# Token-mixing layer: pooling branch, gated linear attention, output projection, residual layer norm

A Trainium2 kernel in Tile, and a series of changes to it. Each change is traced through the code, then its result is given.

The kernel runs one layer over 1,024 prompt tokens and 64 sample tokens: split-precision projections on TensorE, a causal pooling branch, gated linear attention over eight prompt chunks and one sample chunk, then the output projection with residual and layer norm. `Body.emit` is traced twice, as a fast pass that multiplies exponentiated decays into `K` and `Q`, and as a safe pass under `tc.If(v == 1)` that runs when `emit_flag` finds a decay too small. From `i == 4` on, the projection groups are interleaved with queued `gla` and `side` steps. Pools open and close as stacks on the two sides of SBUF; a tile takes its slot at its first write, and waits generated from the recorded accesses order the engines. By the Trainium skill's page "SBUF — State Buffer", about 208 KiB per partition are usable; the safe pass holds 195.1 KiB when `pt` opens and needs 11.6 KiB more for `pt`.

## The inputs

The reference program's inputs, by name, type and shape:

~~~text
x_prompt: float32 [1, 1024, 1024]
x_sample: float32 [8, 8, 1024]
state_pool: float32 [1, 8, 15, 512]
state_gla: float32 [1, 8, 4, 64, 128]
w_in: float32 [1, 1024, 2576]
w_pool_map: float32 [1, 4, 128, 128]
pool_scale: float32 [1, 512]
w_gla_a2: float32 [1, 16, 256]
b_gla_a: float32 [1, 256]
gla_norm_g: float32 [1, 512]
w_out: float32 [1, 1024, 1024]
ln_g: float32 [1, 1024]
ln_b: float32 [1, 1024]
~~~

## The kernel

This version passes the check below.

~~~python
from contextlib import ExitStack
import concourse.bass as bass
import concourse.tile as tile
from concourse import mybir
from concourse._compat import with_exitstack
F32 = mybir.dt.float32
FR = mybir.dt.float32r
I32 = mybir.dt.int32
ALU = mybir.AluOpType
AF = mybir.ActivationFunctionType
AX = mybir.AxisListType
PSUM = bass.MemoryType.PSUM
D = 1024
NP = 1024
NS = 64
NT = NP + NS
CH = [(0, 384), (384, 384), (768, 320)]
NB = 8
HIST = 15
SEG = 8
ALPHA = 2.0 ** 0.25
LN_EPS = 1e-5
RMS_EPS = 1e-6
TAU = 16.0
LIMIT = 60.0
EXT2 = HIST + 256 + NB * (HIST + SEG)
EXP_LN = "natural_log_exp_and_others"
def chunk_of(tok):
    for i, (o, n) in enumerate(CH):
        if o <= tok < o + n:
            return i, tok - o
    raise ValueError(tok)
class Body:
    def __init__(self, tc, io, flag, safe):
        self.tc, self.nc, self.io, self.flag, self.safe = tc, tc.nc, io, flag, safe
        self.u = "s" if safe else "f"
        self.side = []
    def pool(self, name, bufs=1, side="left", space=None):
        kw = {"space": space} if space is not None else {"side": side}
        cm = self.tc.tile_pool(name=f"{name}{self.u}", bufs=bufs, **kw)
        p = cm.__enter__()
        self.cms[name] = cm
        return p
    def close(self, name):
        self.cms.pop(name).__exit__(None, None, None)
    def split(self, hi, lo, raw):
        self.nc.scalar.activation(hi.bitcast(FR), raw, AF.Copy)
        self.nc.vector.tensor_tensor(lo.bitcast(FR), raw, hi, op=ALU.subtract)
    def mm3(self, ps, ahi, alo, bhi, blo, first, last):
        nc = self.nc
        nc.tensor.matmul(ps, ahi.bitcast(FR), bhi.bitcast(FR), start=first, stop=False)
        nc.tensor.matmul(ps, ahi.bitcast(FR), blo.bitcast(FR), start=False, stop=False)
        nc.tensor.matmul(ps, alo.bitcast(FR), bhi.bitcast(FR), start=False, stop=last)
    def run_side(self, n=1):
        for _ in range(n):
            if not self.side:
                return
            self.side.pop(0)()
    def emit(self):
        self.cms = {}
        tc, nc, io, safe = self.tc, self.nc, self.io, self.safe
        const = self.pool("const")
        hlp = self.pool("hl", 3)
        rawp = self.pool("raw", 2)
        vmp = self.pool("vm", 10)
        xp = self.pool("xc", 1, "right")
        psp = self.pool("psp", 2, space=PSUM)
        psg = self.pool("psg", 6, space=PSUM)
        self.psp, self.psg, self.vmp, self.hlp, self.xp = psp, psg, vmp, hlp, xp
        ident = const.tile([128, 128], F32, name="ident")
        mask = const.tile([128, 128], F32, name="mask")
        smask = const.tile([NS, NS], F32, name="smask")
        bmask = const.tile([NS, NB], F32, name="bmask")
        wmap = const.tile([128, 2, 4, 128], F32, name="wmap")
        hist = const.tile([128, 4, NB, HIST], F32, name="hist")
        corr = const.tile([128, 4, 16], F32, name="corr")
        vecs = const.tile([128, 10], F32, name="vecs")
        wa2 = const.tile([16, 256], F32, name="wa2")
        eps = const.tile([128, 2], F32, name="eps")
        dec = const.tile([128, 2, 16], F32, name="dec")
        npool = const.tile([128, 4, 9, HIST], F32, name="npool")
        self.ident, self.mask, self.smask, self.bmask, self.dec = ident, mask, smask, bmask, dec
        self.eps, self.wmap, self.hist, self.corr, self.npool = eps, wmap, hist, corr, npool
        self.scale, self.norm, self.bias = vecs[:, 0:4], vecs[:, 4:8], vecs[:, 8:10]
        self.ones = const.tile([128, 128], F32, name="ones")
        ones = self.ones
        if safe:
            self.B = self.pool("bs").tile([128, 2, NT], F32, name="Bs")
        ep = self.pool("ep", 1)
        et = self.pool("et", 2)
        wmr = ep.tile([128, 4, 128], F32, name="wmr")
        onesf = ep.tile([128, 128], F32, name="onesf")
        wvp = self.pool("wv", 1, "right")
        xt = [xp.tile([128, 2, 8, CH[i][1]], F32, tag=f"xc{i}", name=f"xc{i}") for i in range(3)]
        wv = [wvp.tile([128, 2, 8, 264], F32, name=f"wv{i}") for i in range(2)]
        raws = {}
        def load_piece(what, i, k0, step):
            n = 264 if what == "v" else CH[i][1]
            if what == "v":
                t = rawp.tile([128, 4, n], F32, tag="raw", name="raw")
            else:
                t = hlp.tile([128, 4, n], F32, tag="hl", name="hl")
            for k in range(0, 4, step):
                src = io["wv"][i, :, k0 + k:k0 + k + step] if what == "v" else io[f"xt{i}"][:, k0 + k:k0 + k + step]
                nc.sync.dma_start(t[:, k:k + step], src)
            raws[what, i, k0] = t
        def split_piece(what, i, k0, step):
            t = raws.pop((what, i, k0))
            dst = wv[i] if what == "v" else xt[i]
            for k in range(0, 4, step):
                self.split(dst[:, 0, k0 + k:k0 + k + step], dst[:, 1, k0 + k:k0 + k + step], t[:, k:k + step])
        load_piece("v", 0, 0, 2)
        load_piece("x", 0, 0, 2)
        load_piece("v", 0, 4, 2)
        load_piece("x", 0, 4, 2)
        load_piece("x", 1, 0, 4)
        for t, nm in ((vecs, "vecs"), (wa2, "w_a2"), (ident, "ident"), (mask, "mask"), (smask, "smask"),
                      (bmask, "bmask"), (onesf, "ones"), (wmr, "w_map"), (hist, "hist"), (corr, "corr")):
            nc.gpsimd.dma_start(t, io[nm])
        rst = ep.tile([128, 384], F32, name="rst")
        rst2 = ep.tile([128, 320], F32, name="rst2")
        nc.gpsimd.dma_start(rst, io["rst"])
        nc.gpsimd.dma_start(rst2, io["rst2"])
        nc.gpsimd.memset(eps[:, 0:1], RMS_EPS)
        nc.gpsimd.memset(eps[:, 1:2], LN_EPS)
        nc.scalar.preload_act_table_set(EXP_LN)
        order = [("k", 0), ("k", 1), ("q", 0), ("q", 1)]
        order += [("u", g) for g in range(4)] + [("gp", g) for g in range(4)] + [("gg", g) for g in range(4)]
        base = {"u": 0, "gp": 4, "q": 8, "k": 10, "gg": 12}
        wt = {}
        def load_w(i):
            if i < 16:
                t = rawp.tile([128, 8, 128], F32, tag="raw", name="raw")
                nc.sync.dma_start(t, io["wm"][base[order[i][0]] + order[i][1]])
            else:
                t = rawp.tile([128, 1024], F32, tag="raw", name="raw")
                nc.sync.dma_start(t, io["w_out"][i - 16])
            raws["w", i] = t
        def split_w(i):
            t = hlp.tile([128, 2, 8, 128] if i < 16 else [128, 2, 1024], F32, tag="hl", name="hl")
            self.split(t[:, 0], t[:, 1], raws.pop(("w", i)))
            wt[i] = t
        self.v = {}
        fat = {}
        EQ = EK = None
        if not safe:
            EQ = ep.tile([128, 2, NT], F32, name="EQ")
            EK = ep.tile([128, 2, NT], F32, name="EK")
        tiles = [(0, 0, 128), (0, 128, 128), (0, 256, 128), (1, 0, 128), (1, 128, 128), (1, 256, 128),
                 (2, 0, 128), (2, 128, 128), (2, 256, 64)]
        def v_group(t, half):
            c, o, n = tiles[t]
            ps = psp.tile([128, 512], F32, tag="p", name="psv")
            for k in range(8):
                self.mm3(ps[:n, :264], xt[c][:, 0, k, o:o + n], xt[c][:, 1, k, o:o + n],
                         wv[half][:, 0, k], wv[half][:, 1, k], k == 0, k == 7)
            if half == 0:
                self.v[t] = vmp.tile([128, 4, 128], F32, tag="vm", name="vm")
                fat[t] = et.tile([128, 16], F32, tag="fa", bufs=4, name="fa")
            nc.scalar.activation(self.v[t][:n, 2 * half:2 * half + 2], ps[:n, :256], AF.Copy)
            nc.vector.tensor_copy(fat[t][:n, 8 * half:8 * half + 8], ps[:n, 256:264])
        def g_steps(c):
            o, n = CH[c]
            st = {}
            def s1():
                ps = psg.tile([16, 512], F32, tag="g", name="psfa")
                for t in range(3 * c, 3 * c + 3):
                    _, to, tn = tiles[t]
                    nc.tensor.transpose(ps[:, to:to + tn], fat[t][:tn], ident[:tn, :tn])
                st["fa"] = et.tile([16, 384], F32, tag="faT", name="faT")
                nc.vector.tensor_copy(st["fa"][:, :n], ps[:, :n])
            def s2(p):
                ps = psg.tile([128, 512], F32, tag="g", name="psgl")
                nc.tensor.matmul(ps[:, :n], wa2[:, p * 128:(p + 1) * 128], st["fa"][:, :n], start=True, stop=True)
                ab = et.tile([128, 384], F32, tag="ab", name="ab")
                mn = et.tile([128, 384], F32, tag="mn", name="mn")
                bb = et.tile([128, 384], F32, tag="bb", name="bb")
                b = self.bias[:, p:p + 1]
                nc.scalar.activation(ab[:, :n], ps[:, :n], AF.Abs, bias=b)
                nc.vector.tensor_scalar(mn[:, :n], ps[:, :n], b, 0.0, op0=ALU.add, op1=ALU.min)
                nc.scalar.activation(ab[:, :n], ab[:, :n], AF.Exp, scale=-1.0)
                nc.scalar.activation(ab[:, :n], ab[:, :n], AF.Ln, bias=1.0)
                nc.vector.tensor_tensor(mn[:, :n], mn[:, :n], ab[:, :n], op=ALU.subtract)
                dst = self.B[:, p, o:o + n] if safe else bb[:, :n]
                nc.vector.tensor_tensor_scan(dst, (rst if c < 2 else rst2)[:, :n], mn[:, :n], 0.0,
                                             op0=ALU.mult, op1=ALU.add)
                if not safe:
                    nc.vector.tensor_scalar(dst, dst, -LIMIT * TAU, None, op0=ALU.max)
                    nc.scalar.activation(EQ[:, p, o:o + n], dst, AF.Exp, scale=1.0 / TAU)
                    nc.scalar.activation(EK[:, p, o:o + n], dst, AF.Exp, scale=-1.0 / TAU)
            def s3():
                for i in range(3):
                    if c < 2:
                        e = o + 128 * i + 127
                        if safe:
                            nc.scalar.activation(dec[:, :, 3 * c + i], self.B[:, :, e], AF.Exp, scale=1.0 / TAU)
                        else:
                            nc.vector.tensor_copy(dec[:, :, 3 * c + i], EQ[:, :, e])
                src = self.B if safe else EQ
                if c == 2:
                    parts = [(dec[:, :, 6:8], src[:, :, 895:1024:128]), (dec[:, :, 8:16], src[:, :, 1031:NT:8])]
                    for d, s in parts:
                        if safe:
                            nc.scalar.activation(d, s, AF.Exp, scale=1.0 / TAU)
                        else:
                            nc.vector.tensor_copy(d, s)
            return [s1, lambda: s2(0), lambda: s2(1), s3]
        split_piece("v", 0, 0, 2)
        split_piece("x", 0, 0, 2)
        load_piece("v", 1, 0, 4)
        load_piece("x", 1, 4, 4)
        split_piece("v", 0, 4, 2)
        split_piece("x", 0, 4, 2)
        load_piece("v", 1, 4, 4)
        load_piece("x", 2, 0, 4)
        later = {
            (0, 0, 0): [("s", "v", 1, 0), ("s", "x", 1, 0)],
            (0, 0, 1): [("l", "x", 2, 4), ("s", "v", 1, 4)],
            (0, 1, 0): [("s", "x", 1, 4), ("w", 0)],
            (0, 1, 1): [("s", "x", 2, 0), ("w", 1)],
            (1, 0, 0): [("s", "x", 2, 4)],
            (2, 1, 0): [("sw", 0), ("w", 2)],
        }
        for c in range(3):
            for half in range(2):
                for i, t in enumerate(range(3 * c, 3 * c + 3)):
                    v_group(t, half)
                    for op in later.get((c, half, i), ()):
                        if op[0] == "s":
                            split_piece(*op[1:], 4)
                        elif op[0] == "l":
                            load_piece(*op[1:], 4)
                        elif op[0] == "w":
                            load_w(op[1])
                        else:
                            split_w(op[1])
                    if i != 0:
                        self.run_side()
            self.side += g_steps(c)
        self.close("wv")
        if not safe:
            self.side.append(self.emit_flag)
        kq = self.pool("kq", 1, "right")
        self.K = kq.tile([128, 2, NT], F32, name="K")
        self.Q = kq.tile([128, 2, NT], F32, name="Q")
        self.poolst = {}
        def group(i, c):
            kind, m = order[i]
            o, n = CH[c]
            ps = psp.tile([128, 512], F32, tag="p", name="psm")
            for k in range(8):
                self.mm3(ps[:, :n], wt[i][:, 0, k], wt[i][:, 1, k], xt[c][:, 0, k], xt[c][:, 1, k], k == 0, k == 7)
            src = ps[:, :n]
            if kind == "k":
                if safe:
                    nc.vector.tensor_copy(self.K[:, m, o:o + n], src)
                else:
                    nc.vector.tensor_tensor(self.K[:, m, o:o + n], src, EK[:, m, o:o + n], op=ALU.mult)
            elif kind == "q":
                if safe:
                    nc.vector.tensor_scalar(self.Q[:, m, o:o + n], src, 0.125, None, op0=ALU.mult)
                else:
                    nc.vector.scalar_tensor_tensor(self.Q[:, m, o:o + n], src, 0.125, EQ[:, m, o:o + n],
                                                   op0=ALU.mult, op1=ALU.mult)
            elif kind == "u":
                self.side += self.pool_steps(m, c, src)
            elif kind == "gp":
                sg = self.sgp.tile([128, 384], F32, tag="sg", name="sg")
                nc.scalar.activation(sg[:, :n], src, AF.Silu)
                pm = self.pmix[:, m, o:o + n]
                nc.vector.tensor_tensor(pm, pm, sg[:, :n], op=ALU.mult)
            else:
                sg = self.sgp.tile([128, 384], F32, tag="sg", name="sg")
                nc.scalar.activation(sg[:, :n], src, AF.Silu)
                for t in range(3 * c, 3 * c + 3):
                    _, to, tn = tiles[t]
                    pg = self.v[t][:, m, :tn]
                    nc.vector.scalar_tensor_tensor(pg, sg[:, to:to + tn], self.norm[:, m:m + 1], pg,
                                                   op0=ALU.mult, op1=ALU.mult)
        def unit(i, per_group):
            for c in range(3):
                group(i, c)
                if c == 0:
                    split_w(i + 1)
                    load_w(i + 3)
                self.run_side(per_group)
        for i in range(4):
            unit(i, 2)
        self.run_side(99)
        self.split(wmap[:, 0], wmap[:, 1], wmr)
        nc.scalar.activation(ones.bitcast(FR), onesf, AF.Copy)
        self.close("et")
        self.close("ep")
        pmp = self.pool("pm", 1)
        self.sgp = self.pool("sg", 1 if safe else 2)
        self.pmix = pmp.tile([128, 4, NT], F32, name="pmix")
        self.glp = self.pool("gl", 1)
        self.ptp = self.pool("pt", 2, "right")
        self.S = None
        gla = []
        for c in list(range(8)) + [8]:
            gla += self.gla_steps(c)
        self.gla_q = gla
        def gstep(n):
            for _ in range(n):
                if gla:
                    gla.pop(0)()
        total = len(gla)
        ngroups = 24
        done = 0
        for i in range(4, 16):
            if i == 14:
                assert not gla
                self.run_side(99)
                nc.gpsimd.dma_start(io["o_npool"], npool)
                for name in ["gl", "pt", "kq"]:
                    self.close(name)
                lnp = self.pool("ln", 1)
                lng = lnp.tile([128, 2, D], F32, name="lng")
                nc.gpsimd.dma_start(lng[:, 0], io["ln_g"].partition_broadcast(128))
                nc.gpsimd.dma_start(lng[:, 1], io["ln_b"].partition_broadcast(128))
            for c in range(3):
                gi = (i - 4) * 3 + c
                group(i, c)
                if c == 0:
                    split_w(i + 1)
                    load_w(i + 3)
                if c == 1 and i == 15:
                    split_w(17)
                want = min(total, (gi + 1) * total // ngroups + 1)
                self.run_side(2)
                while done < want:
                    gstep(1)
                    done += 1
        split_w(18)
        wo_a = xp.tile([128, 3, 2, 1024], F32, tag="xc0", name="wo_a")
        wo_b = xp.tile([128, 2, 2, 1024], F32, tag="xc1", name="wo_b")
        wo = {k: wt[16 + k] for k in range(3)}
        wraw = {}
        for k in range(3, 8):
            wo[k] = wo_a[:, k - 3] if k < 6 else wo_b[:, k - 6]
            wraw[k] = (lnp.tile([128, D], F32, tag="hh", bufs=3, name="wr") if k < 6
                       else rawp.tile([128, D], F32, tag="raw", name="wr"))
            nc.sync.dma_start(wraw[k], io["w_out"][k])
        mixt = {}
        xres = {}
        def load_res(t):
            n = tiles[t][2]
            xres[t] = lnp.tile([128, D], F32, tag="xr", bufs=2, name="xr")
            nc.sync.dma_start(xres[t][:n], io["x"][t * 128:t * 128 + n])
        def split_mix(t):
            n = tiles[t][2]
            m = lnp.tile([128, 8, 2, n], F32, tag="mx", bufs=2, name="mx")
            for h, src in ((0, self.pmix[:, :, t * 128:t * 128 + n]), (1, self.v[t][:, :, :n])):
                hi, lo = m[:, 4 * h:4 * h + 4, 0], m[:, 4 * h:4 * h + 4, 1]
                nc.scalar.activation(hi.bitcast(FR), src, AF.Copy)
                nc.vector.tensor_tensor(lo.bitcast(FR), src, hi, op=ALU.subtract)
            mixt[t] = m
        def out_tile(t):
            n = tiles[t][2]
            m = mixt.pop(t)
            ps = [psp.tile([128, 512], F32, tag="p", name="pso0"), psg.tile([128, 512], F32, tag="g", name="pso1")]
            for k in range(8):
                for h in range(2):
                    w = wo[k][:, :, h * 512:(h + 1) * 512]
                    if n == 128:
                        self.mm3(ps[h], m[:, k, 0], m[:, k, 1], w[:, 0], w[:, 1], k == 0, k == 7)
                    else:
                        both = (ps[h], m[:, k].rearrange("p a t -> p (a t)").bitcast(FR), w[:, 0].bitcast(FR))
                        rest = (ps[h][:n], m[:, k, 0].bitcast(FR), w[:, 1].bitcast(FR))
                        if k == 0:
                            nc.tensor.matmul(*both, start=True, stop=False)
                            nc.tensor.matmul(*rest, start=False, stop=False)
                        else:
                            nc.tensor.matmul(*rest, start=False, stop=False)
                            nc.tensor.matmul(*both, start=False, stop=k == 7)
            hh = lnp.tile([128, D], F32, tag="hh", bufs=3, name="hh")
            x = xres.pop(t)
            st = lnp.tile([128, 2, 6], F32, tag="st", bufs=2, name="st")
            if n < 128:
                lo = lnp.tile([NS, D], F32, name="lores")
                for h in range(2):
                    nc.scalar.activation(lo[:, h * 512:(h + 1) * 512], ps[h][64:128], AF.Copy)
                nc.vector.scalar_tensor_tensor(x[:n], x[:n], ALPHA, lo, op0=ALU.mult, op1=ALU.add)
            for h in range(2):
                s = slice(h * 512, (h + 1) * 512)
                nc.vector.scalar_tensor_tensor(hh[:n, s], x[:n, s], ALPHA if n == 128 else 1.0, ps[h][:n],
                                               op0=ALU.mult, op1=ALU.add)
                nc.vector.bn_stats(st[:n, h], hh[:n, s])
            mv = lnp.tile([128, 4], F32, tag="mv", bufs=2, name="mv")
            nc.vector.bn_aggr(mv[:n, 0:2], st[:n])
            nc.scalar.activation(mv[:n, 2:3], mv[:n, 1:2], AF.Ln, bias=eps[:n, 1:2])
            nc.scalar.activation(mv[:n, 3:4], mv[:n, 2:3], AF.Exp, scale=-0.5)
            nc.vector.tensor_scalar(hh[:n], hh[:n], mv[:n, 0:1], mv[:n, 3:4], op0=ALU.subtract, op1=ALU.mult)
            eng = nc.gpsimd if t < 7 else nc.vector
            eng.tensor_tensor(hh[:n], hh[:n], lng[:n, 0], op=ALU.mult)
            eng.tensor_tensor(hh[:n], hh[:n], lng[:n, 1], op=ALU.add)
            nc.sync.dma_start(io["o_y"][t * 128:t * 128 + n], hh[:n])
        load_res(0)
        load_res(1)
        split_mix(0)
        for k in range(3, 8):
            self.split(wo[k][:, 0], wo[k][:, 1], wraw[k])
        nc.scalar.preload_act_table_set(EXP_LN)
        for t in range(9):
            if t + 1 < 9:
                split_mix(t + 1)
            out_tile(t)
            if t + 2 < 9:
                load_res(t + 2)
        for name in ["ln", "sg", "pm"]:
            self.close(name)
        if safe:
            self.close("bs")
        for name in ["vm", "raw", "hl", "const", "xc", "psg", "psp"]:
            self.close(name)
    def emit_flag(self):
        nc = self.nc
        mn = self.flag.tile([128, 1], F32, name="mn1")
        nc.vector.tensor_reduce(mn, self.dec, axis=AX.XY, op=ALU.min)
        ps = self.psg.tile([1, 512], F32, tag="g", name="psfl")
        nc.tensor.transpose(ps[:, :128], mn, self.ident)
        m2 = self.flag.tile([1, 2], F32, name="m2")
        nc.vector.tensor_reduce(m2[:, 0:1], ps[:, :128], axis=AX.X, op=ALU.min)
        nc.vector.tensor_scalar(m2[:, 1:2], m2[:, 0:1], FLAG_MIN, None, op0=ALU.is_lt)
        self.flag_i = self.flag.tile([1, 1], I32, name="flag_i")
        nc.vector.tensor_copy(self.flag_i, m2[:, 1:2])
    def pool_steps(self, g, c, src):
        nc, pt = self.nc, self.ptp
        o, n = CH[c]
        w = 2 ** (g + 1)
        width = HIST + n if c < 2 else EXT2
        ue = pt.tile([128, EXT2], F32, tag="ue", bufs=2, name="ue")
        np_ = n if c < 2 else 256
        prev = self.poolst.get(g)
        if prev is None:
            nc.gpsimd.memset(ue[:, :HIST], 0.0)
        else:
            nc.vector.tensor_copy(ue[:, :HIST], prev[:, 384:384 + HIST])
        self.poolst[g] = ue
        nc.scalar.activation(ue[:, HIST:HIST + np_], src[:, :np_], AF.Copy)
        segs = None
        if c == 2:
            segs = ue[:, HIST + 256:].rearrange("p (b s) -> p b s", b=NB)
            nc.scalar.activation(segs[:, :, HIST:], src[:, np_:].rearrange("p (b s) -> p b s", b=NB), AF.Copy)
            nc.gpsimd.tensor_copy(segs[:, :, :HIST], self.hist[:, g])
            nc.gpsimd.tensor_copy(self.npool[:, g, 0], ue[:, 256:256 + HIST])
            nc.gpsimd.tensor_copy(self.npool[:, g, 1:], segs[:, :, SEG:])
        cur = ue
        for s in range(g + 1):
            d = 2 ** s
            nxt = pt.tile([128, EXT2], F32, tag="ws", bufs=2, name="ws")
            lo = 2 * d - 1
            nc.vector.tensor_tensor(nxt[:, lo:width], cur[:, lo:width], cur[:, lo - d:width - d], op=ALU.add)
            cur = nxt
        if c == 0:
            nc.vector.tensor_tensor(cur[:, HIST:HIST + 16], cur[:, HIST:HIST + 16], self.corr[:, g], op=ALU.mult)
        hl = pt.tile([128, 2, 384], F32, tag="pdhl", bufs=1 if self.safe else 2, name="pdhl")
        pd = pt.tile([128, 384], F32, tag="pd", bufs=1, name="pd")
        nc.vector.scalar_tensor_tensor(pd[:, :np_], cur[:, HIST:HIST + np_], 1.0 / w, ue[:, HIST:HIST + np_],
                                       op0=ALU.mult, op1=ALU.subtract)
        if c == 2:
            cs = cur[:, HIST + 256:EXT2].rearrange("p (b s) -> p b s", b=NB)
            nc.vector.scalar_tensor_tensor(pd[:, np_:n].rearrange("p (b s) -> p b s", b=NB), cs[:, :, HIST:],
                                           1.0 / w, segs[:, :, HIST:], op0=ALU.mult, op1=ALU.subtract)
        self.split(hl[:, 0, :n], hl[:, 1, :n], pd[:, :n])
        def step():
            ps = self.psg.tile([128, 512], F32, tag="g", name="psmap")
            self.mm3(ps[:, :n], self.wmap[:, 0, g], self.wmap[:, 1, g], hl[:, 0, :n], hl[:, 1, :n], True, True)
            nc.scalar.activation(self.pmix[:, g, o:o + n], ps[:, :n], AF.Copy, scale=self.scale[:, g:g + 1])
        return [lambda: None, step]
    def gla_steps(self, c):
        nc, gl = self.nc, self.glp
        sample = c == 8
        t0, n = (128 * c, 128) if not sample else (NP, NS)
        K, Q = self.K[:, :, t0:t0 + n], self.Q[:, :, t0:t0 + n]
        msk = self.smask if sample else self.mask
        st = {}
        rows = [slice(0, 64), slice(64, 128)]
        def g_tile(name):
            return self.psg.tile([128, 512], F32, tag="g", name=name)
        def s1():
            Kst, Qi = K, Q
            am = gl.tile([128, 4, 128], F32, tag="am", bufs=1 if self.safe else 2, name="am")
            st["am"] = am
            if self.safe:
                Kst, Qi = self.safe_scores(c, am, t0, n, sample)
            st["Qi"] = Qi
            pk = g_tile("pskt")
            for p in range(2):
                nc.tensor.transpose(pk[:n, p * 128:(p + 1) * 128], Kst[:, p], self.ident)
            if not self.safe:
                pa = [g_tile("psa0"), g_tile("psa1")]
                for h in range(4):
                    r, p = rows[h % 2], h // 2
                    nc.tensor.matmul(pa[h % 2][:n, p * n:(p + 1) * n], K[r, p], Q[r, p], start=True, stop=True)
            kt = gl.tile([128, 256], F32, tag="kt", bufs=1 if self.safe else 2, name="kt")
            nc.scalar.activation(kt[:n], pk[:n, :256], AF.Copy)
            st["kt"] = kt
            if not self.safe:
                for e in range(2):
                    nc.vector.tensor_tensor(am[:n, e::2, :n], pa[e][:n, :2 * n].rearrange("s (p t) -> s p t", p=2),
                                            msk[:n, :n].unsqueeze(1).broadcast_to([n, 2, n]), op=ALU.mult)
            if sample:
                s0 = self.hlp.tile([128, 2, NB, 128], F32, tag="hl", name="s0")
                nc.sync.dma_start(s0, self.io["s0"])
                st["s0"] = s0
                qb = gl.tile([128, 2, NB, 2, SEG], F32, name="qb")
                nc.gpsimd.memset(qb, 0.0)
                for p in range(2):
                    for h in range(2):
                        nc.vector.tensor_copy(qb[rows[h], p, :, h, :],
                                              Qi[rows[h], p].rearrange("k (b s) -> k b s", b=NB))
                st["qb"] = qb
        def s2():
            v, am, kt = self.v[c], st["am"], st["kt"]
            if not sample:
                pp = g_tile("psp_")
                for h in range(4):
                    p = h // 2
                    nc.tensor.matmul(pp[rows[h % 2], p * 128:(p + 1) * 128], kt[:, h * 64:(h + 1) * 64], v[:, h],
                                     start=True, stop=True)
                po = [g_tile("pso0"), g_tile("pso1")]
                for h in range(4):
                    p, r = h // 2, rows[h % 2]
                    dst = po[h % 2][:, p * 128:(p + 1) * 128]
                    if c > 0:
                        nc.tensor.matmul(dst, self.S[r, p], st["Qi"][r, p], start=True, stop=False)
                    nc.tensor.matmul(dst, v[:, h], am[:, h], start=c == 0, stop=True)
                sn = self.S if self.safe and c > 0 else gl.tile([128, 2, 128], F32, tag="S", bufs=1 if self.safe else 2, name="S")
                ppv = pp[:, :256].rearrange("k (p v) -> k p v", p=2)
                db = self.dec[:, :, c:c + 1].broadcast_to([128, 2, 128])
                if c == 0:
                    if self.safe:
                        nc.vector.tensor_copy(sn, ppv)
                    else:
                        nc.vector.tensor_tensor(sn, ppv, db, op=ALU.mult)
                elif self.safe:
                    nc.vector.tensor_tensor(sn, self.S, db, op=ALU.mult)
                    nc.vector.tensor_tensor(sn, sn, ppv, op=ALU.add)
                else:
                    nc.vector.tensor_tensor(sn, ppv, self.S, op=ALU.add)
                    nc.vector.tensor_tensor(sn, sn, db, op=ALU.mult)
                self.S = sn
                if c == 7:
                    nc.gpsimd.dma_start(self.io["o_sp"], sn)
            else:
                po = g_tile("pso_")
                pov = po[:, :256].rearrange("v (p b h s) -> v p b h s", p=2, b=NB, h=2)
                for p in range(2):
                    for b in range(NB):
                        o = p * 128 + b * 16
                        nc.tensor.matmul(po[:, o:o + 16], st["s0"][:, p, b],
                                         st["qb"][:, p, b].rearrange("k h s -> k (h s)"),
                                         start=p == 0 and b == 0, stop=False)
                for h in range(4):
                    nc.tensor.matmul(pov[:, h // 2, :, h % 2], v[:n, h],
                                     am[:n, h, :n].rearrange("s (b t) -> s b t", b=NB), start=False, stop=h == 3)
            st["po"] = po
            nn = 4 * n
            hl = gl.tile([128, 2, 512], F32, tag="sqhl", bufs=1, name="sqhl")
            sq = gl.tile([128, 512], F32, tag="sq", bufs=1, name="sq")
            if sample:
                nc.scalar.activation(sq[:, :nn], po[:, :nn], AF.Square)
            else:
                for e in range(2):
                    nc.scalar.activation(sq[:, e * 256:(e + 1) * 256], po[e][:, :256], AF.Square)
            self.split(hl[:, 0, :nn], hl[:, 1, :nn], sq[:, :nn])
            st["hl"] = hl
        def s2b(q):
            v, kt, s0 = self.v[c], st["kt"], st["s0"]
            km = gl.tile([NS, 4, 256], F32, name="km")
            nc.vector.tensor_tensor(km, kt[:n].unsqueeze(1).broadcast_to([NS, 4, 256]),
                                    self.bmask[:, 4 * q:4 * q + 4].unsqueeze(2).broadcast_to([NS, 4, 256]),
                                    op=ALU.mult)
            for p in range(2):
                pp = g_tile("pss")
                for b in range(4):
                    for h in range(2):
                        nc.tensor.matmul(pp[rows[h], b * 128:(b + 1) * 128],
                                         km[:, b, (2 * p + h) * 64:(2 * p + h + 1) * 64], v[:n, 2 * p + h],
                                         start=True, stop=True)
                sv = s0[:, p, 4 * q:4 * q + 4]
                pv = pp.rearrange("k (b v) -> k b v", b=4)
                db = self.dec[:, p, 8 + 4 * q:12 + 4 * q].unsqueeze(2).broadcast_to([128, 4, 128])
                if self.safe:
                    nc.vector.tensor_tensor(sv, sv, db, op=ALU.mult)
                    nc.vector.tensor_tensor(sv, sv, pv, op=ALU.add)
                else:
                    nc.vector.tensor_tensor(sv, sv, pv, op=ALU.add)
                    nc.vector.tensor_tensor(sv, sv, db, op=ALU.mult)
            if q == 1:
                nc.gpsimd.dma_start(self.io["o_ss"], s0)
        def s3():
            nn = 4 * n
            hl, po = st["hl"], st["po"]
            pm = g_tile("psms")
            for i in range(2):
                nc.tensor.matmul(pm[:, :nn], self.ones.bitcast(FR), hl[:, i, :nn].bitcast(FR), start=i == 0, stop=i == 1)
            rs = gl.tile([128, 512], F32, tag="rs", bufs=1, name="rs")
            nc.scalar.preload_act_table_set(EXP_LN)
            nc.scalar.activation(rs[:, :nn], pm[:, :nn], AF.Ln, bias=self.eps[:, 0:1])
            nc.scalar.activation(rs[:, :nn], rs[:, :nn], AF.Exp, scale=-0.5)
            page = self.vmp.tile([128, 4, 128], F32, tag="vm", name="vm")
            if not sample:
                for e in range(2):
                    nc.vector.tensor_tensor(page[:, e::2], po[e][:, :256].rearrange("v (p t) -> v p t", p=2),
                                            rs[:, e * 256:(e + 1) * 256].rearrange("v (p t) -> v p t", p=2),
                                            op=ALU.mult)
            else:
                for h in range(4):
                    pov = po[:, :256].rearrange("v (p b h s) -> v p b h s", p=2, b=NB, h=2)
                    rsv = rs[:, :256].rearrange("v (p b h s) -> v p b h s", p=2, b=NB, h=2)
                    nc.vector.tensor_tensor(page[:, h, :n].rearrange("v (b s) -> v b s", b=NB),
                                            pov[:, h // 2, :, h % 2], rsv[:, h // 2, :, h % 2], op=ALU.mult)
            self.v[c] = page
        if sample:
            return [s1, s2, lambda: s2b(0), lambda: s2b(1), s3]
        return [s1, s2, s3]
    def safe_scores(self, c, am, t0, n, sample):
        nc, gl = self.nc, self.glp
        B = self.B[:, :, t0:t0 + n]
        K, Q = self.K[:, :, t0:t0 + n], self.Q[:, :, t0:t0 + n]
        seg = SEG if sample else n
        rows = [slice(0, 64), slice(64, 128)]
        shape = [128, 2, 128]
        def blk(ap, w):
            return ap.rearrange("k p (b s) -> k p b s", s=w)
        def t_(nm):
            return gl.tile(shape, F32, tag=nm, name=nm)[:, :, :n]
        ql, kl = t_("ql"), t_("kl")
        dd = ql
        tmp = gl.tile([128, 4, 128], F32, tag="rs", name="lt")
        lev, first, h = 0, True, seg // 2
        while True:
            if h >= 1:
                w = 2 * h
                r = blk(B, w)[:, :, :, h - 1:h]
                for p in range(2):
                    nc.vector.tensor_tensor(blk(dd, w)[:, p], blk(B, w)[:, p],
                                            r[:, p].broadcast_to([128, n // w, w]), op=ALU.subtract)
                nc.vector.tensor_scalar(kl, dd, 0.0, None, op0=ALU.max)
                nc.vector.tensor_scalar(ql, dd, 0.0, None, op0=ALU.min)
                nc.scalar.activation(ql, ql, AF.Exp, scale=1.0 / TAU)
                nc.vector.tensor_tensor(ql, ql, Q, op=ALU.mult)
                nc.scalar.activation(kl, kl, AF.Exp, scale=-1.0 / TAU)
                nc.vector.tensor_tensor(kl, kl, K, op=ALU.mult)
                q_, k_ = ql, kl
            else:
                q_, k_ = Q, K
            pa = [self.psg.tile([128, 512], F32, tag="g", name=f"psl{e}") for e in range(2)]
            for hd in range(4):
                rr, p = rows[hd % 2], hd // 2
                nc.tensor.matmul(pa[hd % 2][:n, p * n:(p + 1) * n], k_[rr, p], q_[rr, p], start=True, stop=True)
            ml = gl.tile([128, 128], F32, tag="lv", bufs=1, name="lv")
            nc.gpsimd.dma_start(ml, self.io["lvs" if sample else "lvp"][:, lev])
            mb = ml[:n, :n].unsqueeze(1).broadcast_to([n, 2, n])
            dst = am if first else tmp
            for e in range(2):
                nc.vector.tensor_tensor(dst[:n, e::2, :n], pa[e][:n, :2 * n].rearrange("s (p t) -> s p t", p=2), mb,
                                        op=ALU.mult)
            if not first:
                nc.vector.tensor_tensor(am[:n, :, :n], am[:n, :, :n], tmp[:n, :, :n], op=ALU.add)
            first = False
            lev += 1
            if h < 1:
                break
            h //= 2
        qi, ks = t_("ql"), t_("kl")
        nc.scalar.activation(qi, B, AF.Exp, scale=1.0 / TAU)
        nc.vector.tensor_tensor(qi, qi, Q, op=ALU.mult)
        for p in range(2):
            e = blk(B, seg)[:, p, :, seg - 1:seg].broadcast_to([128, n // seg, seg])
            nc.vector.tensor_tensor(blk(ks, seg)[:, p], e, blk(B, seg)[:, p], op=ALU.subtract)
        nc.scalar.activation(ks, ks, AF.Exp, scale=1.0 / TAU)
        nc.vector.tensor_tensor(ks, ks, K, op=ALU.mult)
        return ks, qi
FLAG_MIN = 1.3e-24
@with_exitstack
def layer_kernel(ctx: ExitStack, tc: tile.TileContext, io):
    nc = tc.nc
    flag = ctx.enter_context(tc.tile_pool(name="flag", bufs=1))
    fast = Body(tc, io, flag, False)
    with tc.manual_schedule():
        fast.emit()
    v = nc.values_load(fast.flag_i[0:1, 0:1], min_val=0, max_val=1)
    with tc.If(v == 1):
        Body(tc, io, flag, True).emit()
_OUTS = {"o_y": (NT, D), "o_npool": (128, 4, 9, HIST), "o_sp": (128, 2, 128), "o_ss": (128, 2, NB, 128)}
def _lay_out(x_prompt, x_sample, state_pool, state_gla, w_in, w_pool_map, pool_scale, w_gla_a2, b_gla_a,
             gla_norm_g, w_out, ln_g, ln_b):
    import numpy as np
    def arr(a):
        return np.asarray(a)
    x = np.concatenate([arr(x_prompt)[0], arr(x_sample).reshape(NS, D)], axis=0)
    ins = {"x": x}
    for i, (o, n) in enumerate(CH):
        ins[f"xt{i}"] = x[o:o + n].T.reshape(8, 128, n).transpose(1, 0, 2)
    w = arr(w_in)[0]
    cols = lambda a, b: w[:, a:b].reshape(8, 128, b - a).transpose(1, 0, 2)
    ins["wm"] = np.stack([cols(128 * m, 128 * (m + 1)) for m in range(12)]
                         + [cols(2048 + 128 * m, 2048 + 128 * (m + 1)) for m in range(4)])
    ins["wv"] = np.stack([np.concatenate([cols(1536 + 256 * i, 1792 + 256 * i), cols(2560 + 8 * i, 2568 + 8 * i)], axis=2)
                          for i in range(2)])
    ins["w_out"] = arr(w_out)[0].reshape(8, 128, D)
    ins["w_map"] = arr(w_pool_map)[0].transpose(1, 0, 2)
    ins["w_a2"] = arr(w_gla_a2)[0]
    ins["vecs"] = np.concatenate([arr(pool_scale)[0].reshape(4, 128).T, arr(gla_norm_g)[0].reshape(4, 128).T,
                                  arr(b_gla_a)[0].reshape(2, 128).T], axis=1)
    ins["ln_g"] = arr(ln_g)[0]
    ins["ln_b"] = arr(ln_b)[0]
    ins["hist"] = arr(state_pool)[0].reshape(NB, HIST, 4, 128).transpose(3, 2, 0, 1)
    ins["s0"] = arr(state_gla)[0].reshape(NB, 2, 2, 64, 128).transpose(2, 3, 1, 0, 4).reshape(128, 2, NB, 128)
    ids = np.arange(128)
    ins["ident"] = np.eye(128)
    ins["ones"] = np.full((128, 128), 1.0 / 128)
    ins["mask"] = ids[:, None] <= ids[None, :]
    sid = np.arange(NS)
    same = sid[:, None] // SEG == sid[None, :] // SEG
    ins["smask"] = (sid[:, None] <= sid[None, :]) & same
    ins["bmask"] = sid[:, None] // SEG == np.arange(NB)[None, :]
    corr = np.ones((4, 16))
    for g in range(4):
        for j in range(16):
            corr[g, j] = 2 ** (g + 1) / min(j + 1, 2 ** (g + 1))
    ins["corr"] = np.broadcast_to(corr, (128, 4, 16))
    rst = np.arange(384) % 128 != 0
    rst2 = np.concatenate([np.arange(256) % 128 != 0, np.arange(NS) % SEG != 0])
    ins["rst"] = np.broadcast_to(rst, (128, 384))
    ins["rst2"] = np.broadcast_to(rst2, (128, 320))
    for nm, seg, size in (("lvp", 128, 128), ("lvs", SEG, NS)):
        m = np.zeros((128, 8, 128))
        i = np.arange(size)
        lev, h = 0, seg // 2
        while h >= 1:
            b = i // (2 * h)
            up = i % (2 * h) >= h
            m[:size, lev, :size] = (b[:, None] == b[None, :]) & ~up[:, None] & up[None, :]
            lev, h = lev + 1, h // 2
        m[:size, lev, :size] = np.eye(size)
        ins[nm] = m
    return {k: np.ascontiguousarray(a, dtype=np.float32) for k, a in ins.items()}
def _build(nc, ins):
    io = {k: nc.dram_tensor(k + "_dram", a.shape, F32, kind="ExternalInput").ap() for k, a in ins.items()}
    for k, s in _OUTS.items():
        io[k] = nc.dram_tensor(k + "_dram", s, F32, kind="ExternalOutput").ap()
    with tile.TileContext(nc) as tc:
        layer_kernel(tc, io)
    return {k + "_dram": a for k, a in ins.items()}
def _collect(res):
    import numpy as np
    y = res["o_y_dram"]
    npool = res["o_npool_dram"].transpose(2, 3, 1, 0).reshape(9, HIST, 512)
    sp = res["o_sp_dram"].reshape(2, 64, 2, 128).transpose(2, 0, 1, 3).reshape(1, 1, 4, 64, 128)
    ss = res["o_ss_dram"].reshape(2, 64, 2, NB, 128).transpose(3, 2, 0, 1, 4).reshape(1, NB, 4, 64, 128)
    out = (y[:NP].reshape(1, NP, D), y[NP:].reshape(NB, SEG, D), npool[:1].reshape(1, 1, HIST, 512), sp,
           npool[1:].reshape(1, NB, HIST, 512), ss)
    return tuple(np.ascontiguousarray(a) for a in out)
def kernel(**inputs):
    import concourse.bacc as bacc
    from concourse.bass_utils import run_bass_kernel_spmd
    nc = bacc.Bacc("TRN2", target_bir_lowering=False, num_devices=1)
    arrays = _build(nc, _lay_out(**inputs))
    r = run_bass_kernel_spmd(nc, [arrays], core_ids=[0])
    return _collect(r.results[0])
~~~

## The check

Each version is built for the chip and then run in the instruction-level simulator with its race detector on. The run must end, and the outputs must be finite and agree with the reference within bounds. A version can fail by a data race (a PSUM bank conflict among them), a semaphore race, a deadlock, NaN or inf, wrong values, a read of memory that it has not written, or a refusal by the build. The simulator fills memory that was never written with NaN and refuses most reads of bytes that still belong to an earlier tile. Tile gives a tile its slot at its first write; tiles of one tag take their slots in the order in which the code first writes them, while other ready work may be reordered; a deadlock over slots is found when the kernel is built.

## Change 1, to the kernel above

~~~diff
--- before.py
+++ after.py
@@ -72,6 +72,8 @@
         smask = const.tile([NS, NS], F32, name="smask")
         bmask = const.tile([NS, NB], F32, name="bmask")
         wmap = const.tile([128, 2, 4, 128], F32, name="wmap")
+        wmr = const.tile([128, 4, 128], F32, name="wmr")
+        onesf = const.tile([128, 128], F32, name="onesf")
         hist = const.tile([128, 4, NB, HIST], F32, name="hist")
         corr = const.tile([128, 4, 16], F32, name="corr")
         vecs = const.tile([128, 10], F32, name="vecs")
@@ -287,8 +289,6 @@
         for i in range(4):
             unit(i, 2)
         self.run_side(99)
-        self.split(wmap[:, 0], wmap[:, 1], wmr)
-        nc.scalar.activation(ones.bitcast(FR), onesf, AF.Copy)
         self.close("et")
         self.close("ep")
         pmp = self.pool("pm", 1)
@@ -296,6 +296,8 @@
         self.pmix = pmp.tile([128, 4, NT], F32, name="pmix")
         self.glp = self.pool("gl", 1)
         self.ptp = self.pool("pt", 2, "right")
+        self.split(wmap[:, 0], wmap[:, 1], wmr)
+        nc.scalar.activation(ones.bitcast(FR), onesf, AF.Copy)
         self.S = None
         gla = []
         for c in list(range(8)) + [8]:
@@ -527,7 +529,7 @@
                     if c > 0:
                         nc.tensor.matmul(dst, self.S[r, p], st["Qi"][r, p], start=True, stop=False)
                     nc.tensor.matmul(dst, v[:, h], am[:, h], start=c == 0, stop=True)
-                sn = self.S if self.safe and c > 0 else gl.tile([128, 2, 128], F32, tag="S", bufs=1 if self.safe else 2, name="S")
+                sn = gl.tile([128, 2, 128], F32, tag="S", bufs=2, name="S")
                 ppv = pp[:, :256].rearrange("k (p v) -> k p v", p=2)
                 db = self.dec[:, :, c:c + 1].broadcast_to([128, 2, 128])
                 if c == 0:
@@ -643,6 +645,7 @@
                 nc.vector.tensor_scalar(ql, dd, 0.0, None, op0=ALU.min)
                 nc.scalar.activation(ql, ql, AF.Exp, scale=1.0 / TAU)
                 nc.vector.tensor_tensor(ql, ql, Q, op=ALU.mult)
+                nc.vector.tensor_scalar(kl, dd, 0.0, None, op0=ALU.max)
                 nc.scalar.activation(kl, kl, AF.Exp, scale=-1.0 / TAU)
                 nc.vector.tensor_tensor(kl, kl, K, op=ALU.mult)
                 q_, k_ = ql, kl
~~~

The change adds `wmr` and `onesf` tiles in `const`, moves their split and copy after `close("ep")`, gives `S` two buffers, and adds a computation of `kl` after `ql`. Two things are to be checked: whether the names `wmr` and `onesf` denote live, loaded tiles at the moved reads, and whether `dd` still holds the differences of `B` when the added line reads it.

The line `wmr = ep.tile([128, 4, 128], F32, name="wmr")` remains and rebinds the name, as does its neighbour for `onesf`, so the DMA loads and the moved reads use the `ep` tiles. Opening later pools writes nothing, and their tiles are first written after the moved reads, which therefore find loaded data. The unused `const` pair still reserves 2,048 + 512 B.

With `dd = ql`, the added line runs after `ql` was clamped, exponentiated and multiplied by `Q`. It overwrites `kl` with wrong numbers, a second fault; but it needs a running safe pass, and the build comes first.

Before this change the safe pass holds, in KiB, `const` 11.25, `hl` 24, `raw` 8.25, `vm` 20, `xc` 68, `bs` 8.5, `kq` 17, `pm` 17, `sg` 1.5, `gl` 19.5, `flag` 0.1: 195.1. The `const` pair adds 2.5 and the second `S` 1, giving 198.6. Of 208 KiB, 9.4 remain, while `pt` needs 4 × 1,824 + 3,072 + 1,536 = 11,904 B. The fast pass fits at 206.7, so the safe `pt` is refused.

Verdict: the build refuses it.

Result: the version was refused by the build.

~~~text
ValueError: Not enough space for pool "pts" with 11.625 kb per partition, max_allocated=0 in MemoryType.SB. There was 9.25 kb per partition left
  Pool allocated at kernel.py:41
  line 766, in kernel: arrays = _build(nc, _lay_out(**inputs))
  line 751, in _build: layer_kernel(tc, io)
~~~

## Change 2, to the kernel above

~~~diff
--- before.py
+++ after.py
@@ -652,7 +652,7 @@
             for hd in range(4):
                 rr, p = rows[hd % 2], hd // 2
                 nc.tensor.matmul(pa[hd % 2][:n, p * n:(p + 1) * n], k_[rr, p], q_[rr, p], start=True, stop=True)
-            ml = gl.tile([128, 128], F32, tag="lv", bufs=1, name="lv")
+            ml = gl.tile([128, 128], F32, tag="lv", bufs=2, name="lv")
             nc.gpsimd.dma_start(ml, self.io["lvs" if sample else "lvp"][:, lev])
             mb = ml[:n, :n].unsqueeze(1).broadcast_to([n, 2, n])
             dst = am if first else tmp
@@ -666,7 +666,7 @@
             if h < 1:
                 break
             h //= 2
-        qi, ks = t_("ql"), t_("kl")
+        qi, ks = t_("qi"), t_("ks")
         nc.scalar.activation(qi, B, AF.Exp, scale=1.0 / TAU)
         nc.vector.tensor_tensor(qi, qi, Q, op=ALU.mult)
         for p in range(2):
~~~

The change gives the level mask `lv` two buffers and puts the final `qi` and `ks` of `safe_scores` in tags of their own instead of `ql` and `kl`. Two things are to be checked: whether the enlarged `gl` pool fits in SBUF beside the other pools open in the safe pass, and whether `qi` and `ks` keep their values until the transposes and the `self.S` matmuls have read them.

In the safe pass `gl` holds 19.5 KiB: `sqhl` and `km` 4 each, `am`, `sq` and `rs` 2 each, `kt`, `qb`, `S`, `ql` and `kl` 1 each, and `lv` 0.5. The second `lv` buffer adds 0.5. The tags `qi` and `ks`, each of shape `[128, 2, 128]`, add 1 each, so `gl` becomes 22 KiB.

The other open pools are `const` 11.25, `hl` 24, `raw` 8.25, `vm` 20, `xc` 68, `bs` 8.5, `kq` 17, `pm` 17, `sg` 1.5 and `flag` 0.1, which makes 197.6 in all. Of the 208 KiB usable, 10.4 remain. `pt` opens next: `ue` and `ws` take 2 × 1,824 B each, `pdhl` 3,072 and `pd` 1,536, together 11,904 B or 11.6 KiB. It does not fit.

At the second place, the transposes in `s1` read `ks`, and the `self.S` matmuls in `s2` read `qi`. The next chunk's `s1`, which writes the successors, follows that `s2` in `gla`, so both values last. The fast pass never calls `safe_scores` and keeps its size. The build is refused when the safe pass places `pt`.

Verdict: the build refuses it.

Result: the version was refused by the build.

~~~text
ValueError: Not enough space for pool "pts" with 11.625 kb per partition, max_allocated=0 in MemoryType.SB. There was 10.25 kb per partition left
  Pool allocated at kernel.py:41
  line 763, in kernel: arrays = _build(nc, _lay_out(**inputs))
  line 748, in _build: layer_kernel(tc, io)
~~~

## Change 3, to the kernel above

~~~diff
--- before.py
+++ after.py
@@ -527,7 +527,7 @@
                     if c > 0:
                         nc.tensor.matmul(dst, self.S[r, p], st["Qi"][r, p], start=True, stop=False)
                     nc.tensor.matmul(dst, v[:, h], am[:, h], start=c == 0, stop=True)
-                sn = self.S if self.safe and c > 0 else gl.tile([128, 2, 128], F32, tag="S", bufs=1 if self.safe else 2, name="S")
+                sn = gl.tile([128, 2, 128], F32, tag="S", bufs=2, name="S")
                 ppv = pp[:, :256].rearrange("k (p v) -> k p v", p=2)
                 db = self.dec[:, :, c:c + 1].broadcast_to([128, 2, 128])
                 if c == 0:
~~~

The change makes the safe pass write each new state into a fresh tile of tag `S` with two buffers, where it used to update `self.S` in place. Two things are to be checked: whether the old `self.S` stays intact until the matmuls and the decay multiply have read it, and whether the safe pass has SBUF room for the second `S` buffer.

In `s2` the matmuls with `self.S[r, p]` are issued before `sn` is made. For `c > 0` the safe branch computes `sn` as `self.S` times `db`, then adds `ppv`; `self.S = sn` follows. The tile that chunk c writes takes the slot of chunk c−2's state. That state's last readers are the matmuls and the decay multiply in `s2` of chunk c−1, issued earlier, and the first write waits for them. Chunk c−1's state sits in the other slot, so it stays intact for chunk c's four matmuls and its multiply. The arithmetic equals the in-place form, and chunk 7's DMA to `o_sp` reads the last `sn`.

Before the change the safe pass holds `const` 11.25, `hl` 24, `raw` 8.25, `vm` 20, `xc` 68, `bs` 8.5, `kq` 17, `pm` 17, `sg` 1.5, `gl` 19.5 and `flag` 0.1 KiB: 195.1. A second `[128, 2, 128]` buffer adds 1, giving 196.1. `pt` needs 11,904 B, or 11.6 KiB, and the sum of 207.7 stays under the 208 KiB that the Trainium skill's page "SBUF — State Buffer" gives. The fast pass already had two buffers.

Verdict: it passes the check.

Result: the version passed the check.

## Change 4, to the kernel above

~~~diff
--- before.py
+++ after.py
@@ -296,6 +296,8 @@
         self.pmix = pmp.tile([128, 4, NT], F32, name="pmix")
         self.glp = self.pool("gl", 1)
         self.ptp = self.pool("pt", 2, "right")
+        self.split(wmap[:, 0], wmap[:, 1], wmr)
+        nc.scalar.activation(ones.bitcast(FR), onesf, AF.Copy)
         self.S = None
         gla = []
         for c in list(range(8)) + [8]:
~~~

The change keeps the split of `wmr` and the copy of `onesf` where they are and issues both again after the `pm`, `sg`, `gl` and `pt` pools are opened. Two things are to be checked: whether `wmap` and `ones` hold their final values before the `psmap` and `psms` matmuls read them, and whether `wmr` and `onesf` still own their bytes at the repeated reads.

Outside the split itself, `wmap` is read only by the `psmap` matmuls inside `step`, and `ones` only by the `psms` matmuls in `s3`. The `u` groups queue the former and the loop from `i == 4` issues the latter, so both come after the second set of writes in the code. Each matmul waits for the writes it depends on. No matmul reads either tile between the two sets. The second `self.split` rewrites `hi` on ScalarE and then `lo` on VectorE from the same unchanged `wmr`, so the values repeat.

`pm` opens on the left side at the place where `ep` began, so `pmix`, 17,408 B, comes to cover the 2,048 B of `wmr` and the 512 B of `onesf`. Opening a pool writes nothing, however. `pmix` is first written by the `activation` in `step`, `sg` by a `gp` group, and the `gl` and `pt` tiles by steps and groups of the loop; all follow the repeated reads. A tile's release depends on every recorded access to it, the late reads included, so the first write of `pmix` waits for them, and the reads meet bytes that still belong to `wmr` and `onesf`.

Verdict: it passes the check.

Result: the version passed the check.

## Change 5, on top of change 3

~~~diff
--- before.py
+++ after.py
@@ -72,6 +72,8 @@
         smask = const.tile([NS, NS], F32, name="smask")
         bmask = const.tile([NS, NB], F32, name="bmask")
         wmap = const.tile([128, 2, 4, 128], F32, name="wmap")
+        wmr = const.tile([128, 4, 128], F32, name="wmr")
+        onesf = const.tile([128, 128], F32, name="onesf")
         hist = const.tile([128, 4, NB, HIST], F32, name="hist")
         corr = const.tile([128, 4, 16], F32, name="corr")
         vecs = const.tile([128, 10], F32, name="vecs")
@@ -88,8 +90,6 @@
             self.B = self.pool("bs").tile([128, 2, NT], F32, name="Bs")
         ep = self.pool("ep", 1)
         et = self.pool("et", 2)
-        wmr = ep.tile([128, 4, 128], F32, name="wmr")
-        onesf = ep.tile([128, 128], F32, name="onesf")
         wvp = self.pool("wv", 1, "right")
         xt = [xp.tile([128, 2, 8, CH[i][1]], F32, tag=f"xc{i}", name=f"xc{i}") for i in range(3)]
         wv = [wvp.tile([128, 2, 8, 264], F32, name=f"wv{i}") for i in range(2)]
@@ -287,8 +287,6 @@
         for i in range(4):
             unit(i, 2)
         self.run_side(99)
-        self.split(wmap[:, 0], wmap[:, 1], wmr)
-        nc.scalar.activation(ones.bitcast(FR), onesf, AF.Copy)
         self.close("et")
         self.close("ep")
         pmp = self.pool("pm", 1)
@@ -296,6 +294,8 @@
         self.pmix = pmp.tile([128, 4, NT], F32, name="pmix")
         self.glp = self.pool("gl", 1)
         self.ptp = self.pool("pt", 2, "right")
+        self.split(wmap[:, 0], wmap[:, 1], wmr)
+        nc.scalar.activation(ones.bitcast(FR), onesf, AF.Copy)
         self.S = None
         gla = []
         for c in list(range(8)) + [8]:
@@ -628,8 +628,7 @@
             return ap.rearrange("k p (b s) -> k p b s", s=w)
         def t_(nm):
             return gl.tile(shape, F32, tag=nm, name=nm)[:, :, :n]
-        ql, kl = t_("ql"), t_("kl")
-        dd = ql
+        dd, ql, kl = t_("dd"), t_("ql"), t_("kl")
         tmp = gl.tile([128, 4, 128], F32, tag="rs", name="lt")
         lev, first, h = 0, True, seg // 2
         while True:
@@ -639,10 +638,10 @@
                 for p in range(2):
                     nc.vector.tensor_tensor(blk(dd, w)[:, p], blk(B, w)[:, p],
                                             r[:, p].broadcast_to([128, n // w, w]), op=ALU.subtract)
-                nc.vector.tensor_scalar(kl, dd, 0.0, None, op0=ALU.max)
                 nc.vector.tensor_scalar(ql, dd, 0.0, None, op0=ALU.min)
                 nc.scalar.activation(ql, ql, AF.Exp, scale=1.0 / TAU)
                 nc.vector.tensor_tensor(ql, ql, Q, op=ALU.mult)
+                nc.vector.tensor_scalar(kl, dd, 0.0, None, op0=ALU.max)
                 nc.scalar.activation(kl, kl, AF.Exp, scale=-1.0 / TAU)
                 nc.vector.tensor_tensor(kl, kl, K, op=ALU.mult)
                 q_, k_ = ql, kl
@@ -652,7 +651,7 @@
             for hd in range(4):
                 rr, p = rows[hd % 2], hd // 2
                 nc.tensor.matmul(pa[hd % 2][:n, p * n:(p + 1) * n], k_[rr, p], q_[rr, p], start=True, stop=True)
-            ml = gl.tile([128, 128], F32, tag="lv", bufs=1, name="lv")
+            ml = gl.tile([128, 128], F32, tag="lv", bufs=2, name="lv")
             nc.gpsimd.dma_start(ml, self.io["lvs" if sample else "lvp"][:, lev])
             mb = ml[:n, :n].unsqueeze(1).broadcast_to([n, 2, n])
             dst = am if first else tmp
@@ -666,7 +665,7 @@
             if h < 1:
                 break
             h //= 2
-        qi, ks = t_("ql"), t_("kl")
+        qi, ks = t_("qi"), t_("ks")
         nc.scalar.activation(qi, B, AF.Exp, scale=1.0 / TAU)
         nc.vector.tensor_tensor(qi, qi, Q, op=ALU.mult)
         for p in range(2):
~~~

The change moves `wmr` and `onesf` into `const`, splits them after `close("ep")`, and gives `dd`, `qi`, `ks` their own tags and `lv` two buffers, with `kl` computed after `ql`. Two things are to be checked: whether `dd` keeps the differences of `B` until `kl` is taken from it, and whether the larger `const` and `gl` pools fit in SBUF during the safe pass.

`dd` now has a tag of its own. In each level with `h >= 1` VectorE writes the differences into it, `ql` takes `min` from it, and the exponential and the product with `Q` change only `ql`. The moved `kl` line then reads `dd`, which nothing has written since, so it gets the differences. The next write of `dd` comes in the next level or chunk, after that read. This place holds.

In the version it starts from, the safe pass holds `const` 11.25, `hl` 24, `raw` 8.25, `vm` 20, `xc` 68, `bs` 8.5, `kq` 17, `pm` 17, `sg` 1.5, `gl` 20.5 and `flag` 0.1 KiB: 196.1. Moving `wmr` and `onesf` to `const` adds 2,048 + 512 B; what `ep` saves is of no use, since `ep` is closed by then. In `gl`, `dd`, `qi` and `ks` add 1 KiB each and the second `lv` 0.5. That makes 202.1.

Of 208 KiB usable, 5.9 remain, and `pt` needs 4 × 1,824 + 3,072 + 1,536 = 11,904 B. The fast pass, which has none of the new `gl` tags, fits at 206.7, so the refusal falls on the safe pass's `pt`.

Verdict: the build refuses it.

Result: the version was refused by the build.

~~~text
ValueError: Not enough space for pool "pts" with 11.625 kb per partition, max_allocated=0 in MemoryType.SB. There was 5.75 kb per partition left
  Pool allocated at kernel.py:41
  line 762, in kernel: arrays = _build(nc, _lay_out(**inputs))
  line 747, in _build: layer_kernel(tc, io)
~~~
